# A change to a kernel

A Trainium2 kernel in Tile for eight cores. Each change is traced through the code before it is run; then its result is given, and at the end why.

## The inputs

From the reference program:

~~~python
D_MODEL = 1024
BATCH = 1
SEQ = 512
DEPTH = 1
MEM_LEN = 256
MIX_WIDTH = 768
N_BRANCHES = 3
RNN_BLOCKS = 8
RNN_BLOCK = MIX_WIDTH // RNN_BLOCKS
RNN_CONV = 4
LRU_C = 8.0
GLA_HEADS = 4
GLA_DK = MIX_WIDTH // 2 // GLA_HEADS
GLA_DV = MIX_WIDTH // GLA_HEADS
GLA_LOW_RANK = 16
GLA_NORMALIZER = 16.0
GLA_CHUNK = 64
MEM_HEADS = 4
MEM_HEAD_DIM = MIX_WIDTH // MEM_HEADS
D_FF = 3 * D_MODEL
FFN_CONV = 3
EPS = 1e-6
IN_SPLITS = (MIX_WIDTH, GLA_HEADS * GLA_DK, GLA_HEADS * GLA_DK, GLA_HEADS * GLA_DV,
             GLA_HEADS * GLA_DV, GLA_LOW_RANK, MEM_HEADS * MEM_HEAD_DIM, N_BRANCHES * D_MODEL)
N_IN = sum(IN_SPLITS)
kernel_name = "hybrid_rglru_gla_memxattn_convffn"
~~~

The reference program's inputs, by name, type and shape, before any split over the cores:

~~~text
x: bfloat16 [1, 512, 1024]
mem: bfloat16 [1, 256, 1024]
norm_mix: bfloat16 [1, 1024]
w_in: bfloat16 [1, 1024, 6928]
rnn_conv_w: bfloat16 [1, 4, 768]
rnn_conv_b: bfloat16 [1, 768]
rg_w_a: bfloat16 [1, 8, 96, 96]
rg_b_a: bfloat16 [1, 8, 96]
rg_w_x: bfloat16 [1, 8, 96, 96]
rg_b_x: bfloat16 [1, 8, 96]
rg_lambda: bfloat16 [1, 768]
gla_w_decay: bfloat16 [1, 16, 384]
gla_b_decay: bfloat16 [1, 384]
gla_norm: bfloat16 [1, 768]
mem_norm: bfloat16 [1, 1024]
w_mem_kv: bfloat16 [1, 1024, 1536]
w_branch: bfloat16 [1, 3, 768, 1024]
w_out: bfloat16 [1, 1024, 1024]
norm_ffn: bfloat16 [1, 1024]
w_up: bfloat16 [1, 1024, 6144]
ffn_conv_w: bfloat16 [1, 3, 6144]
ffn_conv_b: bfloat16 [1, 6144]
w_down: bfloat16 [1, 3072, 1024]
final_norm: bfloat16 [1024]
~~~

## The kernel

This version passes the check below.

~~~python
import concourse.bass as bass
import concourse.tile as tile
from concourse import mybir
BF = mybir.dt.bfloat16
F32 = mybir.dt.float32
A = mybir.AluOpType
ACT = mybir.ActivationFunctionType
ALL8 = ("core_a", "core_b", "hbm")
EPS = 1e-6
ET = mybir.EngineType
NLE = "natural_log_exp_and_others"
EXPO = "exp_and_others"
GELU = "gelu_apprx_tanh_and_others"
def input_shard_spec():
    return {
        "rnn_conv_w": (None, None, ALL8),
        "rnn_conv_b": (None, ALL8),
        "rg_w_a": (None, ALL8, None, None),
        "rg_b_a": (None, ALL8, None),
        "rg_w_x": (None, ALL8, None, None),
        "rg_b_x": (None, ALL8, None),
        "rg_lambda": (None, ALL8),
        "gla_w_decay": (None, None, ("core_a", "core_b")),
        "gla_b_decay": (None, ("core_a", "core_b")),
        "gla_norm": (None, ALL8),
        "w_branch": (None, None, None, ALL8),
        "w_out": (None, None, ALL8),
        "norm_ffn": (None, ALL8),
        "w_down": (None, None, ALL8),
        "final_norm": (ALL8,),
    }
def kernel(tc, ins, outs):
    nc = tc.nc
    out = outs[0]
    x = ins["x"]
    mem = ins["mem"]
    w_in = ins["w_in"]
    w_kv = ins["w_mem_kv"]
    w_up = ins["w_up"]
    sp, act, dve, pool, pe = nc.sync, nc.scalar, nc.vector, nc.gpsimd, nc.tensor
    pid_s = sp.partition_id()
    pid_a = act.partition_id()
    pid_g = pool.partition_id()
    half_off = (pe.partition_id() % 2) * 256
    half2 = (dve.partition_id() % 2) * 2
    with (
        tc.sbuf_pool(name="w", bufs=1) as wp,
        tc.psum_pool(name="ps", bufs=8) as pp,
    ):
        def T(shape, dt, name, tag=None, bufs=None):
            kw = {}
            if tag:
                kw["tag"] = tag
            if bufs:
                kw["bufs"] = bufs
            return wp.tile(shape, dt, name=name, **kw)
        def PS(name):
            return pp.tile([128, 512], F32, name=name, tag="mm")
        ga = T([96, 8, 512], BF, "ga")
        gb = T([96, 8, 512], BF, "gb")
        gc = T([96, 8, 2, 256], BF, "gc")
        gm = [T([128, 8, 128], BF, f"gm{q}") for q in range(4)]
        gx = [T([128, 8, 130], BF, f"gx{q}") for q in range(4)]
        gact = [[T([128, 8, 256], BF, f"gact{s}{j}") for j in range(3)] for s in range(2)]
        gy = [T([128, 8, 130], BF, f"gy{q}") for q in range(4)]
        recv = [ga, gb, gc, *gm, *gx, *gact[0], *gact[1], *gy]
        with (
            tc.collective(
                replica_groups=[list(range(8))],
                shared_outs=[t[:] for t in recv],
                sems=len(recv),
            ) as cc,
            tc.manual_schedule(engines={ET.PE, ET.Activation, ET.DVE, ET.Pool, ET.SP}),
        ):
            sem_of = {id(t): s for t, s in zip(recv, cc.sems)}
            def gather(dst, src):
                s = sem_of[id(dst)]
                pat = "R p f -> S p R f" if len(dst.shape) == 3 else "R p a f -> S p R a f"
                inc = cc.remote_dma_broadcast_einops(dst[:], src, remote_sem=s, repeat=pat)
                cc.wait_inc(s, inc, acquire=[dst[:]])
            nrow = T([16, 128], BF, "nrow")
            act.dma_start(out=nrow[0:8, :], in_=ins["norm_mix"][0].rearrange("(k p) -> k p", p=128))
            act.dma_start(out=nrow[8:16, :], in_=ins["mem_norm"][0].rearrange("(k p) -> k p", p=128))
            act.preload_act_table_set(NLE)
            ident = T([128, 128], BF, "ident")
            pool.memset(ident[:], 0.0)
            pool.affine_select(out=ident[:], in_=ident[:], compare_op=A.not_equal, fill=1.0, base=0,
                               pattern=[[-1, 128]], channel_multiplier=1)
            ones = T([128, 128], BF, "ones")
            dve.memset(ones[:], 1.0)
            cst = T([128, 4], F32, "cst")
            dve.memset(cst[:, 0:1], EPS)
            dve.memset(cst[:, 1:2], 1.0)
            dve.memset(cst[:, 2:3], 1e-30)
            dve.memset(cst[:, 3:4], -1.3862943611198906)
            c_eps, c_one, c_tiny, c_lnq = (cst[:, i:i + 1] for i in range(4))
            mhalf = T([128, 2], F32, "mhalf")
            dve.memset(mhalf[:], -0.5)
            rmask = T([96, 8, 64], F32, "rmask", tag="tR")
            dve.memset(rmask[:], 1.0)
            dve.memset(rmask[:, :, 0:1], 0.0)
            zz = T([112, 3 + 512], BF, "zz")
            dve.memset(zz[0:96, 0:3], 0.0)
            def pload(shape, dt, name, src, sub=None):
                t = T(shape, dt, name)
                pool.dma_start(out=t[:] if sub is None else sub(t), in_=src)
                return t
            prow = T([10, 96], BF, "prow")
            pool.dma_start(out=prow[0:4, :], in_=ins["rnn_conv_w"][0])
            pool.dma_start(out=prow[4:5, :], in_=ins["gla_b_decay"][:, :])
            pool.dma_start(out=prow[5:6, :], in_=ins["rnn_conv_b"][:, :])
            pool.dma_start(out=prow[6:7, :], in_=ins["rg_lambda"][:, :])
            pool.dma_start(out=prow[7:8, :], in_=ins["rg_b_a"][0])
            pool.dma_start(out=prow[8:9, :], in_=ins["rg_b_x"][0])
            pool.dma_start(out=prow[9:10, :], in_=ins["gla_norm"][:, :])
            wdec = pload([112, 96], BF, "wdec", ins["gla_w_decay"][0], lambda t: t[96:112, :])
            rga = pload([96, 96], BF, "rga", ins["rg_w_a"][0, 0])
            rgx = pload([96, 96], BF, "rgx", ins["rg_w_x"][0, 0])
            nffn_f = pload([128, 1], F32, "nffn_f", ins["norm_ffn"][0].unsqueeze(1))
            fcw_f = T([128, 2, 3, 3], F32, "fcw_f")
            fcb_f = T([128, 2, 3], F32, "fcb_f")
            par_n = T([128, 16], F32, "par_n")
            par_c = T([96, 10], F32, "par_c")
            nmix_f, nmem_f = par_n[:, 0:8], par_n[:, 8:16]
            rcw_f, bdec_f, rcb_f, rlam_f, rba_f, rbx_f, gln_f = (
                par_c[:, a:b] for a, b in ((0, 4), (4, 5), (5, 6), (6, 7), (7, 8), (8, 9), (9, 10)))
            xt = T([128, 4, 1024], BF, "xt", tag="tA")
            for j in range(4):
                sp.dma_start(out=xt[:, j, :], in_=x[0, j * 128:(j + 1) * 128, :])
            memt = T([128, 2, 1024], BF, "memt", tag="tG")
            def kcols(src, c0, n):
                return src[0, :, bass.ds(c0, n)].rearrange("(k p) n -> p k n", p=128)
            def wcols(name, src, c0, n):
                t = T([128, 8, n], BF, name)
                sp.dma_start(out=t[:], in_=kcols(src, c0, n))
                return t
            head = pid_s // 2
            other = pid_s + 1 - 2 * (pid_s % 2)
            wrd = T([128, 8, 112], BF, "wrd")
            sp.dma_start(out=wrd[:, :, 0:96], in_=kcols(w_in, pid_s * 96, 96))
            sp.dma_start(out=wrd[:, :, 96:112], in_=w_in[0, :, 3072:3088].rearrange("(k p) n -> p k n", p=128))
            wqkv = T([128, 8, 384], BF, "wqkv", tag="tQ")
            for i, c0 in enumerate((head * 96 + 1152, head * 96 + 768, pid_s * 96 + 1536, other * 96 + 1536)):
                sp.dma_start(out=wqkv[:, :, i * 96:(i + 1) * 96], in_=kcols(w_in, c0, 96))
                if i == 1:
                    for j in range(2):
                        sp.dma_start(out=memt[:, j, :], in_=mem[0, j * 128:(j + 1) * 128, :])
            wk, wq, wv = wqkv[:, :, 0:96], wqkv[:, :, 96:192], wqkv[:, :, 192:384]
            wg = wcols("wg", w_in, pid_s * 96 + 2304, 96)
            wkv = T([128, 8, 2, 192], BF, "wkv", tag="tW")
            for e in range(2):
                sp.dma_start(out=wkv[:, :, e, :], in_=kcols(w_kv, head * 192 + 768 * e, 192))
            wmq = wcols("wmq", w_in, head * 192 + 3088, 192)
            wgt = [wcols(f"wgt{n}", w_in, pid_s * 128 + (3856 + 1024 * n), 128) for n in range(3)]
            wb = T([96, 3, 8, 128], BF, "wb")
            for n in (0, 1, 2):
                sp.dma_start(out=wb[:, n], in_=ins["w_branch"][0, n].rearrange("(r p) d -> p r d", p=96))
            xc = T([128, 4, 128], BF, "xc")
            sp.dma_start(out=xc[:], in_=x[0, :, bass.ds(pid_s * 128, 128)].rearrange("(j p) d -> p j d", p=128))
            wo = T([128, 8, 128], BF, "wo")
            sp.dma_start(out=wo[:], in_=ins["w_out"][0].rearrange("(k p) d -> p k d", p=128))
            wu = T([128, 8, 2, 384], BF, "wu")
            sp.dma_start(out=wu[:, :, 0, :], in_=kcols(w_up, pid_s * 384, 384))
            junk_a = T([128, 1024], BF, "junk_a")
            junk_v = T([128, 1024], BF, "junk_v", tag="tJ")
            def stat(eng, src, j, ssq):
                if eng is act:
                    act.activation(junk_a[:], src[:, j, :], ACT.Square, accum_out=ssq[:, j:j + 1])
                else:
                    dve.scalar_tensor_tensor(junk_v[:], src[:, j, :], 1.0, src[:, j, :], A.mult, A.mult,
                                             accum_out=ssq[:, j:j + 1])
            def rstd_small(rst, ssq):
                act.activation(rst, ssq, ACT.Ln, bias=c_eps, scale=1.0 / 1024)
                act.activation(rst, rst, ACT.Exp, scale=-0.5)
            def scaled(eng, dst, src, sc):
                if eng is act:
                    act.mul(dst, src, sc)
                else:
                    dve.tensor_scalar(dst, src, sc, None, A.mult)
            hT = T([128, 8, 512], BF, "hT", tag="tB")
            ssqx = T([128, 4], F32, "ssqx")
            rstx = T([128, 4], F32, "rstx")
            ones_f = T([128, 128], F32, "ones_f")
            dve.memset(ones_f[:], 1.0)
            def warm(n):
                ps = PS("warm")
                for _ in range(n):
                    pe.matmul(ps[:], ones[:], ones[:].unsqueeze(1).to_broadcast([128, 4, 128]), start=True, stop=True)
            warm(6)
            stat(act, xt, 0, ssqx)
            stat(dve, xt, 1, ssqx)
            for hx in range(2):
                banks = [PS(f"trx{hx}{b}") for b in range(4)]
                for jj in range(2):
                    j = 2 * hx + jj
                    for k in range(8):
                        c0 = (k % 2) * 256 + jj * 128
                        pe.matmul(banks[k // 2][:, c0:c0 + 128], xt[:, j, k * 128:(k + 1) * 128], ident[:],
                                  start=True, stop=True)
                    if j == 0:
                        ps_par = PS("ps_par")
                        pe.matmul(ps_par[:, 0:16], nrow[:], ident[0:16, 0:16], start=True, stop=True)
                        act.copy(par_n[:], ps_par[:, 0:16])
                for k in range(8):
                    scaled(act if k // 2 % 2 == 0 else dve, hT[:, k, hx * 256:(hx + 1) * 256],
                           banks[k // 2][:, (k % 2) * 256:(k % 2 + 1) * 256], nmix_f[:, k:k + 1])
            stat(act, xt, 2, ssqx)
            stat(dve, xt, 3, ssqx)
            rstd_small(rstx[:], ssqx[:])
            dgx = T([128, 4, 128], F32, "dgx", tag="dg")
            for j in range(4):
                scaled(dve if j % 2 == 0 else act, dgx[:, j, :], ident[:], rstx[:, j:j + 1])
            KORD = (0, 2, 1, 3, 4, 6, 5, 7)
            def mm8(ps, m, w, k0=0, k1=8):
                for i in range(k0, k1):
                    k = KORD[i]
                    pe.matmul(ps[0:m, :], w(k), hT[:, k, :], start=(i == 0), stop=(i == 7))
            def proj_T(w, m, name):
                ps = PS(name)
                mm8(ps, m, w)
                return ps
            ps_rd = proj_T(lambda k: wrd[:, k, :], 112, "ps_rd")
            ps_k = PS("ps_k")
            mm8(ps_k, 96, lambda k: wk[:, k, :], 0, 6)
            ps_pc = PS("ps_pc")
            pe.matmul(ps_pc[0:96, 0:10], prow[:], ident[0:10, 0:10], start=True, stop=True)
            act.copy(par_c[:], ps_pc[0:96, 0:10])
            ps_bc = PS("ps_bc")
            for j in range(4):
                pe.matmul(ps_bc[:, j * 128:(j + 1) * 128], ones_f[:], dgx[:, j, :], start=True, stop=True)
            mm8(ps_k, 96, lambda k: wk[:, k, :], 6, 8)
            ps_q = PS("ps_q")
            mm8(ps_q, 96, lambda k: wq[:, k, :], 0, 4)
            rbc = T([128, 512], F32, "rbc")
            act.copy(rbc[:], ps_bc[:])
            ssqm = T([128, 2], F32, "ssqm")
            rstm = T([128, 2], F32, "rstm")
            stat(dve, memt, 0, ssqm)
            dve.tensor_tensor(zz[:, 3:515], ps_rd[0:112, :], rbc[0:112, :], A.mult)
            stat(dve, memt, 1, ssqm)
            rdiag = T([96, 4, 96], BF, "rdiag")
            for k in range(4):
                pool.tensor_scalar(rdiag[:, k, :], ident[0:96, 0:96], rcw_f[:, k:k + 1], None, A.mult)
            hb = T([96, 2], F32, "hb")
            pool.tensor_scalar(hb[:, 0:1], rba_f, 0.5, None, A.mult)
            pool.tensor_scalar(hb[:, 1:2], rbx_f, 0.5, None, A.mult)
            gn4 = T([96, 1], F32, "gn4")
            pool.tensor_scalar(gn4[:], gln_f, 0.25, None, A.mult)
            mask = T([128, 128], BF, "mask")
            pool.memset(mask[:], 1.0)
            pool.affine_select(out=mask[:], in_=mask[:], compare_op=A.is_ge, fill=0.0, base=0,
                               pattern=[[1, 128]], channel_multiplier=-1)
            pool.memset(mask[0:64, 64:128], 0.0)
            for gv in range(2):
                pool.dma_start(out=fcw_f[:, gv], in_=ins["ffn_conv_w"][0, :, bass.ds(pid_g * 384 + 3072 * gv, 384)].rearrange("k (p j) -> p k j", j=3))
                pool.dma_start(out=fcb_f[:, gv, :], in_=ins["ffn_conv_b"][0, bass.ds(pid_g * 384 + 3072 * gv, 384)].rearrange("(p j) -> p j", j=3))
            fnb = pload([128, 128], F32, "fnb", ins["final_norm"][:].partition_broadcast(128))
            ps_dec = PS("ps_dec")
            pe.matmul(ps_dec[0:96, :], wdec[96:112, :], zz[96:112, 3:515], start=True, stop=True)
            ps_xr = PS("ps_xr")
            for k in range(4):
                pe.matmul(ps_xr[0:96, :], rdiag[:, k, :], zz[0:96, k:k + 512], start=(k == 0), stop=(k == 3))
            ab = T([96, 512], F32, "ab", tag="tC")
            lsm = T([96, 512], F32, "lsm", tag="tD")
            gcum = T([96, 512], F32, "gcum", tag="tE")
            kb = T([96, 512], F32, "kb", tag="kq", bufs=2)
            qb = T([96, 512], F32, "qb", tag="kq", bufs=2)
            lam = T([96, 2], F32, "lam")
            act.activation(lam[:, 0:1], rlam_f, ACT.Abs)
            act.activation(lam[:, 0:1], lam[:, 0:1], ACT.Exp, scale=-1.0)
            act.activation(lam[:, 0:1], lam[:, 0:1], ACT.Ln, bias=c_one[0:96])
            act.activation(ab[:], ps_dec[0:96, :], ACT.Abs, bias=bdec_f)
            act.activation(ab[:], ab[:], ACT.Exp, scale=-1.0)
            act.activation(ab[:], ab[:], ACT.Ln, bias=c_one[0:96])
            rstd_small(rstm[:], ssqm[:])
            act.preload_act_table_set(EXPO)
            dgm = T([128, 2, 128], F32, "dgm", tag="dg")
            for j in range(2):
                pool.tensor_scalar(dgm[:, j, :], ident[:], rstm[:, j:j + 1], None, A.mult)
            dve.tensor_scalar(lsm[:], ps_dec[0:96, :], bdec_f, 0.0, A.add, A.min)
            xr = T([96, 512], BF, "xr")
            dve.tensor_scalar(xr[:], ps_xr[0:96, :], rcb_f, None, A.add)
            dve.tensor_scalar(lam[:, 1:2], rlam_f, 0.0, 4.0, A.min, A.mult)
            dve.scalar_tensor_tensor(lam[:, 1:2], lam[:, 0:1], -4.0, lam[:, 1:2], A.mult, A.add)
            dve.tensor_tensor(lsm[:], lsm[:], ab[:], A.subtract)
            dve.tensor_tensor_scan(gcum[:], rmask[:].rearrange("p a b -> p (a b)"), lsm[:], 0.0, A.mult, A.add)
            dve.tensor_tensor(kb[:], ps_k[0:96, :], rbc[0:96, :], A.mult)
            mm8(ps_q, 96, lambda k: wq[:, k, :], 4, 8)
            ps_ra, ps_rx = PS("ps_ra"), PS("ps_rx")
            pe.matmul(ps_ra[0:96, :], rga[:], xr[:], start=True, stop=True)
            pe.matmul(ps_rx[0:96, :], rgx[:], xr[:], start=True, stop=True)
            ep = T([96, 512], F32, "ep")
            en = T([96, 512], F32, "en", tag="tF")
            act.activation(en[:], gcum[:], ACT.Exp, scale=-1.0 / 16)
            act.activation(ep[:], gcum[:], ACT.Exp, scale=1.0 / 16)
            ke = T([96, 512], BF, "ke")
            qe = T([96, 512], BF, "qe")
            dve.tensor_tensor(ke[:], kb[:], en[:], A.mult)
            dve.scalar_tensor_tensor(qb[:], ps_q[0:96, :], 96.0 ** -0.5, rbc[0:96, :], A.mult, A.mult)
            dve.tensor_tensor(qe[:], qb[:], ep[:], A.mult)
            vt = T([128, 4, 192], BF, "vt")
            def v_step(h2):
                ps = PS(f"ps_v{h2}")
                for jj in range(2):
                    j = 2 * h2 + jj
                    for k in range(8):
                        pe.matmul(ps[:, jj * 192:(jj + 1) * 192], hT[:, k, j * 128:(j + 1) * 128],
                                  wv[:, k, :], start=(k == 0), stop=(k == 7))
                for jj in range(2):
                    j = 2 * h2 + jj
                    act.mul(vt[:, j, :], ps[:, jj * 192:(jj + 1) * 192], rstx[:, j:j + 1])
            thr = T([96, 512], F32, "thr", tag="tU")
            thi = T([96, 512], F32, "thi")
            aa = T([96, 512], F32, "aa", tag="tF")
            ta = T([96, 512], F32, "ta", tag="tV")
            act.activation(thr[:], ps_ra[0:96, :], ACT.Tanh, bias=hb[:, 0:1], scale=0.5)
            act.activation(thi[:], ps_rx[0:96, :], ACT.Tanh, bias=hb[:, 1:2], scale=0.5)
            pool.tensor_scalar(thi[:], thi[:], 1.0, None, A.add)
            pool.tensor_tensor(thi[:], thi[:], xr[:], A.mult)
            v_step(0)
            v_step(1)
            mT = T([128, 8, 256], BF, "mT", tag="tM")
            for kk in range(4):
                ps = PS(f"trm{kk}")
                for e in range(2):
                    for j in range(2):
                        pe.matmul(ps[:, e * 256 + j * 128:e * 256 + (j + 1) * 128],
                                  memt[:, j, (2 * kk + e) * 128:(2 * kk + e + 1) * 128], ident[:], start=True, stop=True)
                for e in range(2):
                    k = 2 * kk + e
                    scaled(act if kk % 2 == 0 else dve, mT[:, k, :], ps[:, e * 256:(e + 1) * 256], nmem_f[:, k:k + 1])
            ps_kt = PS("ps_kt")
            for j in range(4):
                pe.matmul(ps_kt[:, j * 96:(j + 1) * 96], ke[:, j * 128:(j + 1) * 128], ident[0:96, 0:96],
                          start=True, stop=True)
            ket = T([128, 4, 96], BF, "ket")
            dve.tensor_copy(ket[:].rearrange("p a b -> p (a b)"), ps_kt[:, 0:384])
            ps_sc = PS("ps_sc")
            for j in range(4):
                s = slice(j * 128, (j + 1) * 128)
                pe.matmul(ps_sc[:, s], ke[:, s], qe[:, s], start=True, stop=True)
            scT = T([128, 4, 128], BF, "scT")
            dve.tensor_tensor(scT[:], ps_sc[:].rearrange("p (a b) -> p a b", a=4),
                              mask[:].unsqueeze(1).to_broadcast([128, 4, 128]), A.mult)
            act.activation(ta[:], thr[:], ACT.Tanh, bias=lam[:, 1:2], scale=lam[:, 1:2])
            st = T([96, 7, 192], BF, "st", tag="tS1")
            tst = [None]
            ps_g = proj_T(lambda k: wg[:, k, :], 96, "ps_g")
            pks = {}
            for grp in ((0, 2), (1, 3), (4, 6), (5,)):
                pk = PS(f"ps_kv{grp[0]}")
                for i, c in enumerate(grp):
                    r = (c % 2) * 64
                    pks[c] = pk[0:96, i * 192:(i + 1) * 192]
                    pe.matmul(pks[c], ket[r:r + 64, c // 2, :], vt[r:r + 64, c // 2, :], start=True, stop=True)
            act.activation(aa[:], thr[:], ACT.Exp, bias=lam[:, 1:2], scale=lam[:, 1:2])
            zg = T([96, 512], F32, "zg", tag="kq", bufs=2)
            thg = T([96, 512], F32, "thg", tag="tE")
            dve.tensor_tensor(zg[:], ps_g[0:96, :], rbc[0:96, :], A.mult)
            act.activation(thg[:], zg[:], ACT.Tanh, scale=0.5)
            l2 = T([96, 512], F32, "l2", tag="tC")
            act.preload_act_table_set(NLE)
            act.activation(l2[:], ta[:], ACT.Ln, bias=c_one[0:96], scale=-1.0)
            act.activation(ta[:], ta[:], ACT.Ln, bias=c_tiny[0:96], scale=-2.0)
            ps_bm = PS("ps_bm")
            for j in range(2):
                pe.matmul(ps_bm[0:96, j * 128:(j + 1) * 128], ones_f[:, 0:96], dgm[:, j, :], start=True, stop=True)
            rbm = T([96, 256], F32, "rbm")
            for c in range(7):
                if c == 4:
                    dve.tensor_copy(rbm[:], ps_bm[0:96, 0:256])
                if c == 6:
                    dve.tensor_tensor(ta[:], ta[:], l2[:], A.subtract)
                tn = T([96, 192], F32, f"tst{c}", tag="tst", bufs=3)
                if c == 0:
                    dve.tensor_copy(tn[:], pks[c])
                else:
                    dve.scalar_tensor_tensor(tn[:], tst[0][:], ep[:, c * 64 - 1:c * 64], pks[c], A.mult, A.add)
                if c < 5:
                    pool.tensor_scalar(st[:, c, :], tn[:], ep[:, c * 64 + 63:c * 64 + 64], None, A.mult)
                else:
                    act.mul(st[:, c, :], tn[:], ep[:, c * 64 + 63:c * 64 + 64])
                tst[0] = tn
            pool.tensor_scalar(thg[:], thg[:], 1.0, None, A.add)
            pool.tensor_tensor(thg[:], thg[:], zg[:], A.mult)
            ps_mk = PS("ps_mk")
            for e in range(2):
                for k in range(8):
                    pe.matmul(ps_mk[0:96, e * 256:(e + 1) * 256], wkv[:, k, 0, e * 96:(e + 1) * 96], mT[:, k, :],
                              start=(k == 0), stop=(k == 7))
            act.activation(ta[:], ta[:], ACT.Exp, bias=c_lnq[0:96], scale=0.5)
            mkT = T([96, 2, 256], BF, "mkT")
            dve.tensor_tensor(mkT[:], ps_mk[0:96, :].rearrange("p (a b) -> p a b", a=2),
                              rbm[:].unsqueeze(1).to_broadcast([96, 2, 256]), A.mult)
            mqT = T([96, 2, 256], BF, "mqT")
            ps_mq = PS("ps_mq")
            for e in range(2):
                for k in range(8):
                    pe.matmul(ps_mq[0:96, e * 256:(e + 1) * 256], wmq[:, k, e * 96:(e + 1) * 96],
                              hT[:, k, bass.ds(half_off, 256)], start=(k == 0), stop=(k == 7))
            dve.tensor_copy(mqT[:].rearrange("p a b -> p (a b)"), ps_mq[0:96, :])
            po = [PS("ps_o0"), PS("ps_o1")]
            for hf in range(2):
                for j in range(4):
                    s = slice(j * 128, (j + 1) * 128)
                    pe.matmul(po[hf][0:96, s], vt[:, j, hf * 96:(hf + 1) * 96], scT[:, j, :], start=(j == 0), stop=False)
                    for c in (2 * j, 2 * j + 1):
                        if c == 0:
                            continue
                        sc = slice(c * 64, (c + 1) * 64)
                        pe.matmul(po[hf][0:96, sc], st[:, c - 1, hf * 96:(hf + 1) * 96], qe[:, sc],
                                  start=False, stop=(c == 7))
            sq = T([96, 2, 512], BF, "sq", tag="tS0")
            for hf in range(2):
                act.activation(sq[:, hf, :], po[hf][0:96, :], ACT.Square)
            rown = T([128, 4], F32, "rown")
            SC = 192.0 ** -0.5
            dve.tensor_scalar(rown[:, 0:2], rstx[:, bass.ds(half2, 2)], SC, None, A.mult)
            dve.tensor_scalar(rown[:, 2:4], rown[:, 0:2], -1.0, None, A.mult)
            ps_s = PS("ps_s")
            for t in range(2):
                for e in range(2):
                    pe.matmul(ps_s[:, t * 256:(t + 1) * 256], mqT[:, e, t * 128:(t + 1) * 128], mkT[:, e, :],
                              start=(e == 0), stop=(e == 1))
            ps_ss = PS("ps_ss")
            for hf in range(2):
                pe.matmul(ps_ss[0:96, :], ones[0:96, 0:96], sq[:, hf, :], start=(hf == 0), stop=(hf == 1))
            mx = T([128, 2], F32, "mx")
            sm = T([128, 2], F32, "sm")
            dve.tensor_tensor(thi[:], thi[:], ta[:], A.mult)
            dve.reduce_max(mx[:], ps_s[:].rearrange("p (a b) -> p a b", a=2), axis=mybir.AxisListType.X)
            dve.tensor_tensor(mx[:], mx[:], rown[:, 2:4], A.mult)
            oa = T([96, 512], BF, "oa")
            dve.tensor_tensor_scan(oa[:], aa[:], thi[:], 0.0, A.mult, A.add)
            gather(ga, oa[:])
            pr = T([128, 2, 256], F32, "pr", tag="tJ")
            prb = T([128, 2, 256], BF, "prb")
            for t in range(2):
                act.activation(pr[:, t, :], ps_s[:, t * 256:(t + 1) * 256], ACT.Exp, bias=mx[:, t:t + 1],
                               scale=rown[:, t:t + 1], accum_out=sm[:, t:t + 1])
            ro = T([96, 512], F32, "ro", tag="tD")
            act.activation(ro[:], ps_ss[0:96, :], ACT.Ln, bias=c_eps[0:96], scale=1.0 / 192)
            act.activation(ro[:], ro[:], ACT.Exp, scale=-0.5)
            dve.reciprocal(sm[:], sm[:])
            for t in range(2):
                dve.tensor_scalar(prb[:, t, :], pr[:, t, :], sm[:, t:t + 1], 0.5, A.mult, A.mult)
            thn = T([128, 3, 512], BF, "thn", tag="tG")
            mv = T([128, 2, 192], BF, "mv")
            ps_mv = [PS(f"ps_mv{e}") for e in range(2)]
            def mv_step(e):
                for k in range(8):
                    pe.matmul(ps_mv[e][:, 0:192], mT[:, k, e * 128:(e + 1) * 128], wkv[:, k, 1, :],
                              start=(k == 0), stop=(k == 7))
                act.mul(mv[:, e, :], ps_mv[e][:, 0:192], rstm[:, e:e + 1])
            dve.scalar_tensor_tensor(thg[:], po[0][0:96, :], gn4[:], thg[:], A.mult, A.mult)
            def gate_mm(n):
                return proj_T(lambda k: wgt[n][:, k, :], 128, f"ps_gt{n}")
            def gate_ev(n, ps):
                zt = T([128, 512], F32, f"zt{n}", tag="kq", bufs=2)
                dve.tensor_tensor(zt[:], ps[:], rbc[:], A.mult)
                act.activation(thn[:, n, :], zt[:], ACT.Tanh, scale=0.5)
            gps = gate_mm(0)
            mv_step(0)
            ps_pt = PS("ps_pt")
            for m_ in range(2):
                for t in range(2):
                    pe.matmul(ps_pt[:, m_ * 256 + t * 128:m_ * 256 + (t + 1) * 128], prb[:, t, m_ * 128:(m_ + 1) * 128],
                              ident[:], start=True, stop=True)
            pT = T([128, 2, 256], BF, "pT")
            dve.tensor_copy(pT[:].rearrange("p a b -> p (a b)"), ps_pt[:])
            mv_step(1)
            ob = T([96, 512], BF, "ob")
            dve.tensor_tensor(ob[:], thg[:], ro[:], A.mult)
            gather(gb, ob[:])
            ps_oc = PS("ps_oc")
            for e in range(2):
                for m_ in range(2):
                    pe.matmul(ps_oc[0:96, e * 256:(e + 1) * 256], mv[:, m_, e * 96:(e + 1) * 96], pT[:, m_, :],
                              start=(m_ == 0), stop=(m_ == 1))
            oc = T([96, 2, 256], BF, "oc")
            dve.tensor_copy(oc[:].rearrange("p a b -> p (a b)"), ps_oc[0:96, :])
            gather(gc, oc[:])
            fdiag = T([128, 2, 2, 3, 128], BF, "fdiag", tag="tQ")
            for gv in range(2):
                for k in range(3):
                    pool.tensor_scalar(fdiag[:, gv, 1, k, :], ident[:], fcw_f[:, gv, k, 2:3], None, A.mult)
            act.preload_act_table_set(GELU)
            gate_ev(0, gps)
            act.dma_start(out=wu[:, :, 1, :], in_=kcols(w_up, pid_a * 384 + 3072, 384))
            gate_ev(1, gate_mm(1))
            gate_ev(2, gate_mm(2))
            for gv in range(2):
                for k in range(3):
                    dve.tensor_scalar(fdiag[:, gv, 0, k, :], ident[:], fcw_f[:, gv, k, 1:2], None, A.mult)
            mg = [T([128, 128], BF, f"mg{q}") for q in range(4)]
            tms = [T([128, 3, 128], BF, f"tm{q}", tag=f"tS{q % 2}") for q in range(4)]
            def proj_step(q, mid=None):
                tl = slice(q * 128, (q + 1) * 128)
                tm = tms[q]
                ps = [PS(f"ps_p{q}{i}") for i in range(2)]
                for n in range(3):
                    for r in range(8):
                        if n == 1 and r == 4 and mid is not None:
                            mid()
                        if n == 2:
                            rhs = gc[:, 2 * (r // 2) + q // 2, r % 2, (q % 2) * 128:(q % 2 + 1) * 128]
                        else:
                            rhs = (ga, gb)[n][:, r, tl]
                        pe.matmul(ps[n // 2][:, (n % 2) * 128:(n % 2 + 1) * 128], wb[:, n, r, :], rhs,
                                  start=(r == 0), stop=(r == 7))
                dve.scalar_tensor_tensor(tm[:, 0:2, :], thn[:, 0:2, tl], 1.0,
                                         ps[0][:, 0:256].rearrange("p (a b) -> p a b", a=2), A.add, A.mult)
                dve.tensor_tensor(tm[:, 0, :], tm[:, 0, :], tm[:, 1, :], A.add)
                dve.scalar_tensor_tensor(tm[:, 2, :], thn[:, 2, tl], 1.0, ps[1][:, 0:128], A.add, A.mult)
                dve.tensor_tensor(mg[q][:], tm[:, 0, :], tm[:, 2, :], A.add)
                gather(gm[q], mg[q][:])
            def put_hilo(dst, v):
                n = v.shape[-1]
                dve.tensor_copy(dst[:, 0:n], v)
                dve.tensor_tensor(dst[:, n:2 * n], v, dst[:, 0:n], A.subtract)
            x2b = [T([128, 256], BF, f"x2b{s}") for s in range(2)]
            xs = [T([128, 130], BF, f"xs{q}") for q in range(4)]
            sqx = [T([128, 128], BF, f"sqx{q}") for q in range(4)]
            wps = {}
            def wout_mm(q):
                ps = wps[q] = PS(f"ps_wo{q}")
                pe.matmul(ps[:, 0:128], xc[:, q, :], ident[:], start=True, stop=False)
                for k in range(8):
                    pe.matmul(ps[:, 0:128], wo[:, k, :], gm[q][:, k, :], start=False, stop=(k == 7))
                act.activation(sqx[q][:], ps[:, 0:128], ACT.Square)
            def wout_ev(q):
                dve.tensor_scalar(xs[q][:, 0:128], wps[q][:, 0:128], nffn_f[:], None, A.mult)
            def wout_x2(q):
                act.copy(x2b[q // 2][:, (q % 2) * 128:(q % 2 + 1) * 128], wps[q][:, 0:128])
            def wout_st(q):
                pst = PS(f"ps_st{q}")
                pe.matmul(pst[:, 0:1], sqx[q][:], ones[:, 0:1], start=True, stop=True)
                put_hilo(xs[q][:, 128:130], pst[:, 0:1])
                gather(gx[q], xs[q][:])
            rbf = T([128, 2, 256], F32, "rbf", tag="tR")
            def rbf_stat(s):
                rs = T([128, 2], F32, f"rs2{s}")
                for t in range(2):
                    dve.reduce_sum(rs[:, t:t + 1], gx[2 * s + t][:, :, 128:130], axis=mybir.AxisListType.XY)
                dve.tensor_scalar(rs[:], rs[:], 1.0 / 1024, EPS, A.mult, A.add)
                pool.tensor_tensor(rs[:], rs[:], mhalf[:], A.pow)
                return rs
            def rbf_dg(s, rs):
                dg = T([128, 2, 128], BF, f"dgf{s}", tag="dgf")
                for t in range(2):
                    dve.tensor_scalar(dg[:, t, :], ident[:], rs[:, t:t + 1], None, A.mult)
                return dg
            def rbf_bc(s, dg):
                psb = PS(f"ps_bc{s}")
                for t in range(2):
                    pe.matmul(psb[:, t * 128:(t + 1) * 128], ones[:], dg[:, t, :], start=True, stop=True)
                act.copy(rbf[:, s, :], psb[:, 0:256])
            ub = T([128, 2, 3, 2 + 512], BF, "ub", tag="tA")
            dve.memset(ub[:, :, :, 0:2], 0.0)
            def up_half(ps, s, j, c, mid=None):
                for gv in range(2):
                    for k in range(8):
                        if gv == 1 and k == 2 and mid is not None:
                            mid()
                        pe.matmul(ps[:, gv * 256 + c * 128:gv * 256 + (c + 1) * 128], wu[:, k, gv, j::3],
                                  gx[2 * s + c][:, k, 0:128], start=(k == 0), stop=(k == 7))
            def up_mm(s, j, mid=None):
                ps = PS(f"ps_u{s}{j}")
                up_half(ps, s, j, 0)
                up_half(ps, s, j, 1, mid)
                return ps
            def up_ev(s, j, ps):
                dve.tensor_tensor(ub[:, :, j, 2 + 256 * s:258 + 256 * s], ps[:].rearrange("p (a b) -> p a b", a=2),
                                  rbf[:, s, :].unsqueeze(1).to_broadcast([128, 2, 256]), A.mult)
            def up_conv(s, j):
                gl = T([128, 256], BF, f"gl{s}{j}", tag="gl", bufs=3)
                av = T([128, 256], BF, f"av{s}{j}", tag="av", bufs=3)
                def u(gv, k):
                    return ub[:, gv, j, 256 * s + k:256 * s + k + 256]
                if j > 0:
                    pc = [PS(f"ps_c{s}{j}{gv}") for gv in range(2)]
                    for gv in range(2):
                        for k in range(3):
                            pe.matmul(pc[gv][:, 0:256], fdiag[:, gv, j - 1, k, :], u(gv, k), start=(k == 0), stop=(k == 2))
                    act.activation(gl[:], pc[0][:, 0:256], ACT.Gelu_apprx_tanh, bias=fcb_f[:, 0, j:j + 1])
                    dve.scalar_tensor_tensor(av[:], pc[1][:, 0:256], fcb_f[:, 1, j:j + 1], gl[:], A.add, A.mult)
                    return av
                else:
                    cvt = T([128, 2, 256], F32, f"cv{s}{j}", tag=("tU", "tV")[s])
                    cv = [cvt[:, gv, :] for gv in range(2)]
                    for gv in range(2):
                        act.activation(cv[gv], u(gv, 2), ACT.Identity, bias=fcb_f[:, gv, j:j + 1],
                                       scale=fcw_f[:, gv, 2, j:j + 1])
                    for k in (1, 0):
                        for gv in range(2):
                            dve.scalar_tensor_tensor(cv[gv], u(gv, k), fcw_f[:, gv, k, j:j + 1], cv[gv], A.mult, A.add)
                    act.activation(gl[:], cv[0], ACT.Gelu_apprx_tanh)
                    def fin():
                        dve.tensor_tensor(av[:], cv[1], gl[:], A.mult)
                        send(s, j, av)
                    return fin
            def send(s, j, av):
                gather(gact[s][j], av[:])
            yq = T([128, 4], F32, "yq")
            ys = [T([128, 130], BF, f"ys{q}") for q in range(4)]
            def down_mm(s, mid=None):
                psd = [PS(f"ps_d{s}{t}") for t in range(2)]
                for t in range(2):
                    pe.matmul(psd[t][:, 0:128], x2b[s][:, t * 128:(t + 1) * 128], ident[:], start=True, stop=False)
                for i in range(6):
                    if i == 2 and mid is not None:
                        mid()
                    for j, t in ((i // 2, i % 2) if s == 0 else (i % 3, i // 3),):
                        for r in range(8):
                            pe.matmul(psd[t][:, 0:128], gact[s][j][:, r, t * 128:(t + 1) * 128], wd[:, r, j, :], start=False,
                                      stop=(j == 2 and r == 7))
                for t in range(2):
                    q = 2 * s + t
                    act.activation(junk_a[:, 0:128], psd[t][:, 0:128], ACT.Square, accum_out=yq[:, q:q + 1])
                    dve.tensor_tensor(ys[q][:, 0:128], psd[t][:, 0:128], fnb[:], A.mult)
                    put_hilo(ys[q][:, 128:130], yq[:, q:q + 1])
                    gather(gy[q], ys[q][:])
            ot4 = T([128, 4, 8, 128], BF, "ot4", tag="tB")
            rsf = T([128, 4], F32, "rsf")
            def out_red(q):
                dve.reduce_sum(rsf[:, q:q + 1], gy[q][:, :, 128:130], axis=mybir.AxisListType.XY)
            def out_rstd(q0, n):
                r = rsf[:, q0:q0 + n]
                act.activation(r, r, ACT.Ln, bias=c_eps, scale=1.0 / 1024)
                act.activation(r, r, ACT.Exp, scale=-0.5)
            def out_fin(q):
                dve.tensor_scalar(ot4[:, q], gy[q][:, :, 0:128], rsf[:, q:q + 1], None, A.mult)
                sp.dma_start(out=out[0, q * 128:(q + 1) * 128, :], in_=ot4[:, q].rearrange("p r d -> p (r d)"))
            for q in range(3):
                proj_step(q)
            wout_mm(0)
            wout_ev(0)
            proj_step(3, lambda: wout_st(0))
            wout_x2(0)
            wout_mm(1)
            wout_ev(1)
            wout_mm(2)
            wout_st(1)
            wout_ev(2)
            wout_x2(1)
            pss = PS("ps_u00")
            up_half(pss, 0, 0, 0, lambda: wout_st(2))
            wout_mm(3)
            wout_ev(3)
            wout_x2(2)
            rs = rbf_stat(0)
            up_half(pss, 0, 0, 1, lambda: wout_st(3))
            dg = rbf_dg(0, rs)
            wout_x2(3)
            ps2 = PS("ps_u01")
            up_half(ps2, 0, 1, 0, lambda: rbf_bc(0, dg))
            up_ev(0, 0, pss)
            up_half(ps2, 0, 1, 1)
            rs = rbf_stat(1)
            up_ev(0, 1, ps2)
            dg = rbf_dg(1, rs)
            fin = up_conv(0, 0)
            wd = T([128, 8, 3, 128], BF, "wd", tag="tW")
            act.dma_start(out=wd[:], in_=ins["w_down"][0].rearrange("(r p j) d -> p r j d", p=128, j=3))
            fin()
            pss = up_mm(0, 2, lambda: (send(0, 1, up_conv(0, 1)), rbf_bc(1, dg)))
            up_ev(0, 2, pss)
            pss = up_mm(1, 0, lambda: send(0, 2, up_conv(0, 2)))
            up_ev(1, 0, pss)
            pss = up_mm(1, 1)
            up_ev(1, 1, pss)
            fin = up_conv(1, 0)
            fin()
            pss = up_mm(1, 2)
            up_ev(1, 2, pss)
            send(1, 1, up_conv(1, 1))
            def last_conv():
                send(1, 2, up_conv(1, 2))
                act.preload_act_table_set(NLE)
            down_mm(0, last_conv)
            down_mm(1)
            out_red(0)
            out_red(1)
            out_rstd(0, 2)
            out_fin(0)
            out_fin(1)
            for q in (2, 3):
                out_red(q)
                out_rstd(q, 1)
                out_fin(q)
~~~

## The check

Each version is built for the chip and then run in the instruction-level simulator with its race detector on. The run must end, and the outputs must be finite and agree with the reference within bounds. A version can fail by a data race, a semaphore race, a deadlock, NaN or inf, wrong values, a read of memory that it has not written, or a refusal by the build. The simulator fills memory that was never written with NaN and refuses most reads of bytes that still belong to an earlier tile. Tile gives a tile its slot at its first write; tiles of one tag take their slots in the order in which the code first writes them, while other ready work may be reordered; a deadlock over slots is found when the kernel is built.

## Change 1, to the kernel above

~~~diff
--- before.py
+++ after.py
@@ -1,6 +1,7 @@
 import concourse.bass as bass
 import concourse.tile as tile
 from concourse import mybir
+U16 = mybir.dt.uint16
 BF = mybir.dt.bfloat16
 F32 = mybir.dt.float32
 A = mybir.AluOpType
@@ -60,9 +61,9 @@
         gb = T([96, 8, 512], BF, "gb")
         gc = T([96, 8, 2, 256], BF, "gc")
         gm = [T([128, 8, 128], BF, f"gm{q}") for q in range(4)]
-        gx = [T([128, 8, 130], BF, f"gx{q}") for q in range(4)]
+        gx = [T([128, 8, 130], U16, f"gx{q}") for q in range(4)]
         gact = [[T([128, 8, 256], BF, f"gact{s}{j}") for j in range(3)] for s in range(2)]
-        gy = [T([128, 8, 130], BF, f"gy{q}") for q in range(4)]
+        gy = [T([128, 8, 130], U16, f"gy{q}") for q in range(4)]
         recv = [ga, gb, gc, *gm, *gx, *gact[0], *gact[1], *gy]
         with (
             tc.collective(
@@ -514,12 +515,8 @@
                 dve.scalar_tensor_tensor(tm[:, 2, :], thn[:, 2, tl], 1.0, ps[1][:, 0:128], A.add, A.mult)
                 dve.tensor_tensor(mg[q][:], tm[:, 0, :], tm[:, 2, :], A.add)
                 gather(gm[q], mg[q][:])
-            def put_hilo(dst, v):
-                n = v.shape[-1]
-                dve.tensor_copy(dst[:, 0:n], v)
-                dve.tensor_tensor(dst[:, n:2 * n], v, dst[:, 0:n], A.subtract)
             x2b = [T([128, 256], BF, f"x2b{s}") for s in range(2)]
-            xs = [T([128, 130], BF, f"xs{q}") for q in range(4)]
+            xs = [T([128, 130], U16, f"xs{q}") for q in range(4)]
             sqx = [T([128, 128], BF, f"sqx{q}") for q in range(4)]
             wps = {}
             def wout_mm(q):
@@ -529,19 +526,19 @@
                     pe.matmul(ps[:, 0:128], wo[:, k, :], gm[q][:, k, :], start=False, stop=(k == 7))
                 act.activation(sqx[q][:], ps[:, 0:128], ACT.Square)
             def wout_ev(q):
-                dve.tensor_scalar(xs[q][:, 0:128], wps[q][:, 0:128], nffn_f[:], None, A.mult)
+                dve.tensor_scalar(xs[q][:, 0:128].bitcast(BF), wps[q][:, 0:128], nffn_f[:], None, A.mult)
             def wout_x2(q):
                 act.copy(x2b[q // 2][:, (q % 2) * 128:(q % 2 + 1) * 128], wps[q][:, 0:128])
             def wout_st(q):
                 pst = PS(f"ps_st{q}")
                 pe.matmul(pst[:, 0:1], sqx[q][:], ones[:, 0:1], start=True, stop=True)
-                put_hilo(xs[q][:, 128:130], pst[:, 0:1])
+                dve.tensor_copy(xs[q][:, 128:130].bitcast(F32), pst[:, 0:1])
                 gather(gx[q], xs[q][:])
             rbf = T([128, 2, 256], F32, "rbf", tag="tR")
             def rbf_stat(s):
                 rs = T([128, 2], F32, f"rs2{s}")
                 for t in range(2):
-                    dve.reduce_sum(rs[:, t:t + 1], gx[2 * s + t][:, :, 128:130], axis=mybir.AxisListType.XY)
+                    dve.reduce_sum(rs[:, t:t + 1], gx[2 * s + t][:, :, 128:130].bitcast(F32), axis=mybir.AxisListType.XY)
                 dve.tensor_scalar(rs[:], rs[:], 1.0 / 1024, EPS, A.mult, A.add)
                 pool.tensor_tensor(rs[:], rs[:], mhalf[:], A.pow)
                 return rs
@@ -563,7 +560,7 @@
                         if gv == 1 and k == 2 and mid is not None:
                             mid()
                         pe.matmul(ps[:, gv * 256 + c * 128:gv * 256 + (c + 1) * 128], wu[:, k, gv, j::3],
-                                  gx[2 * s + c][:, k, 0:128], start=(k == 0), stop=(k == 7))
+                                  gx[2 * s + c][:, k, 0:128].bitcast(BF), start=(k == 0), stop=(k == 7))
             def up_mm(s, j, mid=None):
                 ps = PS(f"ps_u{s}{j}")
                 up_half(ps, s, j, 0)
@@ -601,8 +598,7 @@
                     return fin
             def send(s, j, av):
                 gather(gact[s][j], av[:])
-            yq = T([128, 4], F32, "yq")
-            ys = [T([128, 130], BF, f"ys{q}") for q in range(4)]
+            ys = [T([128, 130], U16, f"ys{q}") for q in range(4)]
             def down_mm(s, mid=None):
                 psd = [PS(f"ps_d{s}{t}") for t in range(2)]
                 for t in range(2):
@@ -616,20 +612,24 @@
                                       stop=(j == 2 and r == 7))
                 for t in range(2):
                     q = 2 * s + t
-                    act.activation(junk_a[:, 0:128], psd[t][:, 0:128], ACT.Square, accum_out=yq[:, q:q + 1])
-                    dve.tensor_tensor(ys[q][:, 0:128], psd[t][:, 0:128], fnb[:], A.mult)
-                    put_hilo(ys[q][:, 128:130], yq[:, q:q + 1])
+                    act.activation(junk_a[:, 0:128], psd[t][:, 0:128], ACT.Square,
+                                   accum_out=ys[q][:, 128:130].bitcast(F32))
+                    dve.tensor_tensor(ys[q][:, 0:128].bitcast(BF), psd[t][:, 0:128], fnb[:], A.mult)
                     gather(gy[q], ys[q][:])
+                    if q == 2:
+                        out_red(0)
+                        out_red(1)
+                        out_rstd(0, 2)
             ot4 = T([128, 4, 8, 128], BF, "ot4", tag="tB")
             rsf = T([128, 4], F32, "rsf")
             def out_red(q):
-                dve.reduce_sum(rsf[:, q:q + 1], gy[q][:, :, 128:130], axis=mybir.AxisListType.XY)
+                dve.reduce_sum(rsf[:, q:q + 1], gy[q][:, :, 128:130].bitcast(F32), axis=mybir.AxisListType.XY)
             def out_rstd(q0, n):
                 r = rsf[:, q0:q0 + n]
                 act.activation(r, r, ACT.Ln, bias=c_eps, scale=1.0 / 1024)
                 act.activation(r, r, ACT.Exp, scale=-0.5)
             def out_fin(q):
-                dve.tensor_scalar(ot4[:, q], gy[q][:, :, 0:128], rsf[:, q:q + 1], None, A.mult)
+                dve.tensor_scalar(ot4[:, q], gy[q][:, :, 0:128].bitcast(BF), rsf[:, q:q + 1], None, A.mult)
                 sp.dma_start(out=out[0, q * 128:(q + 1) * 128, :], in_=ot4[:, q].rearrange("p r d -> p (r d)"))
             for q in range(3):
                 proj_step(q)
@@ -679,9 +679,6 @@
                 act.preload_act_table_set(NLE)
             down_mm(0, last_conv)
             down_mm(1)
-            out_red(0)
-            out_red(1)
-            out_rstd(0, 2)
             out_fin(0)
             out_fin(1)
             for q in (2, 3):
~~~

### Trace

1. Hunks in diff order.
- `U16 = mybir.dt.uint16` adds a name.
- `gx` and `gy` become U16, shape `[128, 8, 130]` kept, 2080 bytes per partition as before.
- `put_hilo` goes; `xs` becomes U16 `[128, 130]`.
- `wout_ev` writes `xs[q][:, 0:128].bitcast(BF)`; `wout_st` copies `pst[:, 0:1]` into `xs[q][:, 128:130].bitcast(F32)`; `rbf_stat` reduces `gx[...][:, :, 128:130].bitcast(F32)`.
- `up_half` reads `gx` through `.bitcast(BF)`.
- `yq` goes, `ys` becomes U16; in `down_mm` the Square's `accum_out` lands in `ys[q][:, 128:130].bitcast(F32)`, the product in a BF view, and at `q == 2` `out_red(0)`, `out_red(1)`, `out_rstd(0, 2)` are called.
- `out_red` and `out_fin` read `gy` through F32 and BF views.
- The three calls after `down_mm(1)` go.
No PSUM bank or semaphore is added.

2. Do the names exist when used? `out_red`, `out_rstd` and `rsf` are bound in `kernel` after `def down_mm`, but before `down_mm(0, last_conv)` is called, so the closure finds them. With s=0, q is 0 and 1, and the branch is not taken; with s=1, t=0, q is 2 and it runs once; q=3 skips it. `put_hilo` had two callers, `wout_st` and `down_mm`, both rewritten. `yq` had its only uses in `down_mm`, both rewritten. No dangling name remains.

3. Are the F32 views aligned and well shaped? A row of `xs` is 260 bytes. Columns 128:130 begin at byte 256 and hold 4 bytes, so the view is `[128, 1]` F32. In `gx`, row r begins at byte 260r: for r=0 the view starts at 256, for r=4 at 1296, for r=7 at 2076, ending at 2080. All are multiples of 4, and the row step of 130 U16 elements is exactly 65 F32 elements. The Trainium skill's SBUF page asks an operand to start at a multiple of its element size; these offsets meet it given the tile starts, which the allocation pads to 32 bytes. The view for the reduce is `[128, 8, 1]`.

4. Do the bytes mean the same on both sides of the wire? `gather(gx[q], xs[q][:])` has U16 at source and destination, so no cast arises; `gy` likewise. `pat` is picked by `len(dst.shape) == 3`, unchanged. The pattern `"R p f -> S p R f"` puts a sender's 130 halfwords into row R, so the two halves of a float stay adjacent and in order. `gact`, `gm`, `ga`, `gb`, `gc` are still BF at both ends.

5. Numbers. Before, the sum of squares travelled as bf16 high plus bf16 remainder, and the reduce added 16 values. Now one exact fp32 travels, and the reduce adds 8. `reduce_sum` writes `rs` or `rsf`, both F32, so accumulation is not in low precision. The `1.0 / 1024` factors still match a sum over eight cores of 128 columns. Values are at least as exact as before.

6. Are all of the source bytes written before each gather? For `xs`: `wout_ev(0)` runs before `wout_st(0)` (called inside `proj_step(3, ...)` at n=1, r=4); `wout_ev(1)`, `wout_ev(2)` and `wout_ev(3)` each precede their `wout_st`. Columns 0:128 and 128:130 together cover all 130. For `ys`, the Square's accumulator fills 128:130 and `tensor_tensor` fills 0:128, both before `gather(gy[q], ys[q][:])`. No unwritten bytes are sent.

7. New: the gather of `ys` has two producers, ACT for 4 bytes and DVE for 256. Formerly DVE wrote everything, columns 128:130 after reading ACT's `yq`. Can the send leave before ACT's accumulator lands? The source AP `ys[q][:]` covers columns 0:130, and the dependency is taken from the access history of the tile, so both writers are awaited; Tile generates all semaphores, also under a manual order. The accumulator output is already a tracked write: the earlier `put_hilo` on DVE depended on `yq` through the same mechanism. A view through `bitcast` names the same tile's bytes. How the builder implements `bitcast` is not printed.

8. Operand legality. ACT writes `accum_out` as F32 in SBUF, main output BF in `junk_a`: the ACTIVATE may give an accumulator output. DVE `tensor_copy` takes one PSUM input, F32 output in SBUF. `tensor_tensor(ys..., psd, fnb)` has one PSUM input and one SBUF input, satisfying the PSUM page's limit of one PSUM tensor. The matmul's `rhs` view is bf16 `[128, 128]`, beside bf16 `wu[:, k, gv, j::3]`. No raw U16 reaches a compute engine, as every compute use is through a view: `rbf_stat`, `up_half`, `out_red`, `out_fin`, `wout_ev`, `wout_st`, `down_mm` are all converted.

9. Does ACT's Square and DVE's product on `psd[t]` collide in the bank? Both read the same bank and quadrants, which is an error on the chip if simultaneous. Tile's bank tracker serialises a same-bank pair from two engines, so the reads are ordered; the operand regions are unaltered by the diff.

10. Does the moved block make a wait cycle? DVE order is now: product q=2, reduce `gy[0]`, reduce `gy[1]`, product q=3. ACT order: Square q=2, Ln, Exp, Square q=3. The reduces wait for `gy[0]` and `gy[1]` from eight cores. Each core sends those in `down_mm(0)`, before its own `down_mm(1)` reaches the branch; those sends need `gact[0]`, `x2b[0]` and earlier work only. Nothing in producing `ys[0]` or `ys[1]` needs any core's `gy[3]`, so there is no cross-core cycle. The gathers keep their order gy0, gy1, gy2, gy3. On one core, ACT's Ln waits for DVE's reduce, and DVE's reduce does not wait for Ln. Product q=3 may wait for Square q=3 through the bank, which follows Exp, which follows reduces already issued earlier on DVE. The chain ends.

11. Tags and tables. `rsf` has its own tag, first written at `out_red(0)` by DVE; columns 0 and 1 are written before `out_rstd(0, 2)` reads them. `out_red(2)` and `out_red(3)` write other columns later. `ot4` on `tB` is still first written in `out_fin(0)`, after `hT`'s last reader. For Ln and Exp, `act.preload_act_table_set(NLE)` runs in `last_conv` within `down_mm(0)`, before `down_mm(1)`; the last Gelu is in that same `last_conv`. Square already ran under NLE at the kernel's start.

12. Weighing. No fault was found. The riskiest new access is ACT's accumulator write into `ys[q][:, 128:130].bitcast(F32)` read by the remote DMA; `gather(gy[q], ys[q][:])`, whose source covers that column pair, closes it. The residue is the builder's handling of a widening `bitcast` on the strided `[128, 8, 2]` view, whose offsets and steps divide evenly. The forecast is that the version passes.

Verdict before the run: it passes the check (chance of passing: 87 in 100).

### Result

The version passed the check.

## Why change 1 passed

A near version produced NaN or inf:

~~~text
concourse.bass_interp.WorkerFailure: Worker process crashed during simulation: 1 (exit code 1), 3 (exit code 1), 6 (exit code 1), 7 (exit code 1)
Worker 1 raised bass_rust.NonfiniteError: xs1_761 has 2 nan elements, 0.01201923076923077%
(The other workers' errors are in this exception's `raised`, and on stderr.)
~~~

From that version to this one (the hunks that bear on the fault; 3 others are left out):

~~~diff
--- before.py
+++ after.py
@@ -2,4 +2,5 @@
 import concourse.tile as tile
 from concourse import mybir
+U16 = mybir.dt.uint16
 BF = mybir.dt.bfloat16
 F32 = mybir.dt.float32
@@ -61,7 +62,7 @@
         gc = T([96, 8, 2, 256], BF, "gc")
         gm = [T([128, 8, 128], BF, f"gm{q}") for q in range(4)]
-        gx = [T([128, 8, 130], BF, f"gx{q}") for q in range(4)]
+        gx = [T([128, 8, 130], U16, f"gx{q}") for q in range(4)]
         gact = [[T([128, 8, 256], BF, f"gact{s}{j}") for j in range(3)] for s in range(2)]
-        gy = [T([128, 8, 130], BF, f"gy{q}") for q in range(4)]
+        gy = [T([128, 8, 130], U16, f"gy{q}") for q in range(4)]
         recv = [ga, gb, gc, *gm, *gx, *gact[0], *gact[1], *gy]
         with (
@@ -516,5 +517,5 @@
                 gather(gm[q], mg[q][:])
             x2b = [T([128, 256], BF, f"x2b{s}") for s in range(2)]
-            xs = [T([128, 130], BF, f"xs{q}") for q in range(4)]
+            xs = [T([128, 130], U16, f"xs{q}") for q in range(4)]
             sqx = [T([128, 128], BF, f"sqx{q}") for q in range(4)]
             wps = {}
@@ -526,5 +527,5 @@
                 act.activation(sqx[q][:], ps[:, 0:128], ACT.Square)
             def wout_ev(q):
-                dve.tensor_scalar(xs[q][:, 0:128], wps[q][:, 0:128], nffn_f[:], None, A.mult)
+                dve.tensor_scalar(xs[q][:, 0:128].bitcast(BF), wps[q][:, 0:128], nffn_f[:], None, A.mult)
             def wout_x2(q):
                 act.copy(x2b[q // 2][:, (q % 2) * 128:(q % 2 + 1) * 128], wps[q][:, 0:128])
@@ -598,5 +599,5 @@
             def send(s, j, av):
                 gather(gact[s][j], av[:])
-            ys = [T([128, 130], BF, f"ys{q}") for q in range(4)]
+            ys = [T([128, 130], U16, f"ys{q}") for q in range(4)]
             def down_mm(s, mid=None):
                 psd = [PS(f"ps_d{s}{t}") for t in range(2)]
~~~

Packing an fp32 sum of squares into two 16-bit columns is safest where those columns carry no float type, and that is where the version could most easily have broken. In the near version `xs` was `T([128, 130], BF, f"xs{q}")`, while the sum went in as raw fp32 bits through `xs[q][:, 128:130].bitcast(F32)`: the printed hunks do not change that store, and their context already lacks `put_hilo`. Read as bf16, the low half of an fp32 value is an arbitrary pattern, and one with all exponent bits set and a nonzero fraction is NaN.

The message names `xs1_761` with 2 nan elements, 0.01201923076923077%. A tile of 128 × 130 holds 16640 elements, and 2 / 16640 is that percentage, so the whole tile was counted under its declared type. The message does not give the columns; likely both lie in the packed pair. Only workers 1, 3, 6 and 7 are listed, which fits a fault that depends on data bits.

Here `xs` is U16, where no pattern is a NaN, and `xs[q][:, 0:128].bitcast(BF)` restores bf16 for the payload. `gx`, `gy` and `ys` are retyped alike, so each gather still joins equal types. The deciding rule is a finiteness check in the dtype of the view that is read, here the gather's source `xs[q][:]`, which has no bitcast and so has the tile's declared type. In the message, `NonfiniteError` gives the check, and the count of 16640 elements fits that view. On a chip the near version's BF-to-BF gather would involve no cast, so harm there is unlikely (not run).

The trace in hindsight. The forecast was right. Steps 3 and 4 hold: byte 256 is 4-aligned, row offsets 260r + 256 stay so, and sender and receiver share U16. The trace never asked why the tiles became U16, nor what a low fp32 half means when read as bf16, so the risk shown by the near run went unnamed; step 12 ranked the accumulator write first instead. Steps 7 and 12 left the builder's handling of `bitcast` open; the pass settles that for the build and simulator, including the strided view read by `reduce_sum`. Step 10's absence of a wait cycle is borne out by the run ending.

To carry over. When raw fp32 bits are packed into columns of a 16-bit tile, check the dtype of each view through which they are read, which is the tile's declared type where the read has no bitcast: through a bf16 view a half word can read as NaN to the simulator's finiteness check, through a uint16 view it cannot.
